# A change to a kernel

A Trainium2 kernel in raw Bass for eight cores. Each change is traced through the code before it is run; then its result is given, and at the end why.

## The inputs

From the reference program:

~~~python
D_MODEL = 1024
BATCH = 8
SEQ = 2048
DEPTH = 2
MEM_LEN = 256
XA_HEADS = 4
XA_HEAD_DIM = D_MODEL // XA_HEADS
D_FF = 2816
FOURIER_WIDTH = D_MODEL // 2
FOURIER_GROUPS = 4
FOURIER_GC = FOURIER_WIDTH // FOURIER_GROUPS
CONV_WIDTH = D_MODEL // 2
CONV_GROUPS = 4
CONV_GC = CONV_WIDTH // CONV_GROUPS
CONFORMER_K = 31
EVEN_IN = FOURIER_WIDTH + 2 * CONV_WIDTH
EVEN_MIX = FOURIER_WIDTH + CONV_WIDTH
SHORT_WIDTH = D_MODEL
SHORT_K = 3
N_EVEN = (DEPTH + 1) // 2
N_ODD = DEPTH // 2
N_NORMS = 8
EPS = 1e-6
HALF = 0.5
kernel_name = "hybrid_fourier_conformer_shortconv_encoder"
def setup_inputs(seed: int = 0) -> dict:
    key = jax.random.key(seed)
    ks = jax.random.split(key, 24)
    f32 = jnp.float32
    def nrm(k, shape, fan_in):
        return jax.random.normal(k, shape, f32) * (fan_in ** -0.5)
    def gain(k, shape):
        return 1.0 + 0.05 * jax.random.normal(k, shape, f32)
    def bias(k, shape):
        return 0.02 * jax.random.normal(k, shape, f32)
    return {
        "x": jax.random.normal(ks[0], (BATCH, SEQ, D_MODEL), f32),
        "mem": jax.random.normal(ks[1], (BATCH, MEM_LEN, D_MODEL), f32),
        "norm_g": gain(ks[2], (DEPTH, N_NORMS, D_MODEL)),
        "mem_norm_g": gain(ks[3], (DEPTH, D_MODEL)),
        "ffn_w_gate": nrm(ks[4], (DEPTH, 2, D_MODEL, D_FF), D_MODEL),
        "ffn_w_up": nrm(ks[5], (DEPTH, 2, D_MODEL, D_FF), D_MODEL),
        "ffn_w_down": nrm(ks[6], (DEPTH, 2, D_FF, D_MODEL), D_FF),
        "xa_wq": nrm(ks[7], (DEPTH, D_MODEL, D_MODEL), D_MODEL),
        "xa_wkv": nrm(ks[8], (DEPTH, D_MODEL, 2 * D_MODEL), D_MODEL),
        "xa_wo": nrm(ks[9], (DEPTH, D_MODEL, D_MODEL), D_MODEL),
        "ev_w_in": nrm(ks[10], (N_EVEN, D_MODEL, EVEN_IN), D_MODEL),
        "ev_fourier_w": nrm(ks[11], (N_EVEN, FOURIER_GROUPS, FOURIER_GC, FOURIER_GC), FOURIER_GC),
        "ev_dw_w": nrm(ks[12], (N_EVEN, CONFORMER_K, CONV_WIDTH), CONFORMER_K),
        "ev_dw_b": bias(ks[13], (N_EVEN, CONV_WIDTH)),
        "ev_gn_g": gain(ks[14], (N_EVEN, CONV_WIDTH)),
        "ev_gn_b": bias(ks[15], (N_EVEN, CONV_WIDTH)),
        "ev_w_out": nrm(ks[16], (N_EVEN, EVEN_MIX, D_MODEL), EVEN_MIX),
        "od_w_in": nrm(ks[17], (N_ODD, D_MODEL, 3 * SHORT_WIDTH), D_MODEL),
        "od_conv_w": nrm(ks[18], (N_ODD, SHORT_K, SHORT_WIDTH), SHORT_K),
        "od_w_out": nrm(ks[19], (N_ODD, SHORT_WIDTH, D_MODEL), SHORT_WIDTH),
    }
~~~

## The kernel

This version passes the check below. Parts that the changes do not touch are left out, as marked.

~~~python
import numpy as np
import concourse.bass as bass
import concourse.mybir as mybir
from concourse.bass_utils import run_bass_kernel_spmd
F32 = mybir.dt.float32
BF16 = mybir.dt.bfloat16
AF = mybir.ActivationFunctionType
ALU = mybir.AluOpType
AX = mybir.AxisListType
D = 1024
S = 2048
DFF = 2816
NJ = DFF // 128
MEM = 256
L = 2
TB = 512
NT = S // 128
# ... lines 18 to 25 left out
OFF_X = 0
# ... lines 27 to 38 left out
OFF_IDM = OFF_ONES + 256 + 64
# ... lines 40 to 59 left out
    for s_ in range(4):
# ... lines 61 to 139 left out
        self.h = nc.alloc_semaphore("s_" + name)
        self.n = 0
        self.at = {}
        self.before = before.at if before else {}
# ... lines 144 to 157 left out
    def wait_ge(self, sem, value):
        if self.got.get(sem.h, 0) < value:
            self.got[sem.h] = value
            self.e.wait_ge(sem.h, value)
# ... lines 162 to 166 left out
        self.before = before.at if before else {}
# ... lines 168 to 205 left out
        for hf in range(2):
# ... lines 207 to 226 left out
        for hf in range(2):
# ... lines 228 to 230 left out
def build(before=None):
# ... lines 232 to 242 left out
    def sb(name, off, shape, dt):
        return nc.alloc_sbuf_tensor_at(name, [128] + list(shape), dt, offset=SB_BASE + off)
    def ar(name, off, shape, dt):
        assert off + int(np.prod(shape)) * (2 if dt == BF16 else 4) <= ARENA_BYTES, name
        return sb(name, OFF_ARENA + off, shape, dt)
# ... lines 248 to 264 left out
    IDM = sb("idm_sb", OFF_IDM, [128], BF16)
# ... lines 266 to 268 left out
    SM = sb("sm", OFF_ONES + 256, [16], F32)
    PP = [nc.alloc_psum_tensor("pp%d" % i, [128, 2 * TB], F32) for i in range(4)]
    P = [PP[b // 2][:, (b % 2) * TB:(b % 2 + 1) * TB] for b in range(8)]
    XN = ar("XN", A_XN, [S // 32, 8, 32], BF16)
    XA = ar("XA", A_XN, [NT, 8, 128], BF16)
    TR = sb("TR", OFF_X + 37888, [D], BF16)
    TRA = ar("TRA", 116736, [D], BF16)
    H = ar("H", A_H, [NJ, 1024], BF16)
    WD = ar("WD", A_WD, [NJ, D], BF16)
    PNL = [[ar("PNL0_%d" % i, 114688 + i * 2048, [D], BF16) for i in range(2)], [ar("PNL1", 94208, [D], BF16)]]
    PTL = [ar("PTL%d" % i, 118784 + i * 2048, [8, 128], BF16) for i in range(2)]
    YB = ar("YB", 32768, [4, S], BF16)
# ... lines 281 to 290 stand in the diff
    CB = ar("CB", 118784, [NCB], BF16)
    E5 = ar("E5", 122368, [4], BF16)
    FK = ar("FK", 122400, [4], BF16)
    VK = ar("VK", 122432, [4], BF16)
# ... lines 295 to 303 stand in the diff
    CE = ar("CE", 65536 + 4 * 5120, [8, 2], F32)
    BE = ar("BE", 65536 + 4 * 5120 + 1024, [8], F32)
# ... lines 306 to 312 stand in the diff
    VW = [[ar("VW0_%d" % i, 98304 + i * 2048, [D], BF16) for i in range(8)],
          [ar("VW1_%d" % i, 81920 + i * 2048 if i < 5 else 100352 + (i - 5) * 2048, [D], BF16) for i in range(8)]]
    PT = [[ar("PT%d_%d" % (k, i), (65536, 92160)[k] + i * 2048, [8, 128], BF16) for i in range(4)] for k in range(2)]
    PN = [[ar("PN%d_%d" % (k, i), (73728, 32768)[k] + i * 2048, [D], BF16) for i in range(2)] for k in range(2)]
# ... lines 317 to 323 left out
    mm = sem("mm")
# ... lines 325 to 337 left out
    xnt = sem("xnt")
# ... lines 339 to 345 left out
    conv1 = sem("conv")
# ... lines 347 to 351 left out
    scl = sem("scaled")
    yb = sem("yb")
# ... lines 354 to 366 left out
    bw = sem("turn_out")
# ... lines 368 to 376 left out
    bank = ring("bank", 8)
# ... lines 378 to 387 left out
    def tbs(tb):
        return slice(tb * TB, (tb + 1) * TB)
    def kk_(kk):
        return slice(kk * 128, (kk + 1) * 128)
# ... lines 392 to 413 left out
    def freed(e, w, n):
        fed[1] += n
        feed(e, w, fed[1] + NSLOT)
# ... lines 417 to 533 left out
    def tile_turn_pe(e, w, u, t, fixed):
        i = xring["x", u, t]
        w.wait_ge(idl, 16)
        w.wait_ge(xnt, xnt["x", u, t])
        if fixed:
            p = bank.take_pair_at(w, TURNS, ("xt", u, t), ca, ("xt", u, t))
        else:
            p = bank.take_pair(w, ("xt", u, t), ca, ("xt", u, t))
        for kk in range(8):
            ins = e.matmul(PP[p][:, kk_(kk)], lhsT=XNT[i][:, kk_(kk)], rhs=IDM[:, :], start=True, stop=True)
        ins.then_inc(mm.h, mm.tick("xt", u, t))
    def tile_turn_act(e, w, u, t):
        w.wait_ge(mm, mm["xt", u, t])
        if subs[u][0] == "att":
            out, src = XA[:, t, :, :], PP[bank["xt", u, t]][:, :].rearrange("p (k t) -> p k t", k=8)
        else:
            out, src = xn_tile(t), turned(bank["xt", u, t])
        e.activation(out=out, in_=src, func=AF.Copy).then_inc(ca.h, ca.tick("xt", u, t))
# ... lines 552 to 557 left out
    def sp_load(e, w, u, t):
        if subs[u][0] == "ffn":
            n = turn_no(u, t) - 6
            if n >= NT:
                k, tp = ffns[n // NT - 1], n % NT
                w.wait_ge(xs[tp], xs[tp][k, tp])
                w.wait_ge(xnt, xnt["x", k + 1, tp])
        if subs[u - 1][0] == "att":
            w.wait_ge(xnt, xnt["x", u, NT - 1])
            for tp in range(10, NT):
                w.wait_ge(xs[tp], xs[tp][u - 1, tp])
        if subs[u][0] == "mix":
            for tp in range(NT):
                w.wait_ge(xs[tp], xs[tp][u - 1, tp])
            w.wait_ge(xnt, xnt["x", u, NT - 1])
        if u == 0:
            src = xd
        else:
            src = xrd
            w.wait_ge(xs[t], xs[t][u - 1, t])
        e.dma_start(out=xtile(u, t), in_=src[tr(t), :]).then_inc(xl[t].h, xl[t].tick16(u, t))
# ... lines 579 to 602 left out
    def chain_act(e, w, u, t, t0, half):
        act_sq_post(e, w, u, t, half)
        if u + 1 < NU and t > t0 and not held_post(u, t):
            act_sq_pre(e, w, u + 1, t - 1)
# ... lines 607 to 695 left out
    def head_tiles(u, t):
        return (6 + 2 * t, 7 + 2 * t) if u == 0 and 1 <= t <= 4 else ()
# ... lines 698 to 726 left out
    def ffn_pe(e, w, u, l, f):
        for hf in range(2):
            for j in range(NJ):
# ... lines 730 to 733 left out
                quarter(e, b, g[:, 0:TB], part(lo(hf), 0), True).then_inc(mm.h, mm.tick("p1", u, hf, j))
# ... lines 735 to 737 left out
                quarter(e, c, up[:, 0:TB], sums(SA1), True).then_inc(mm.h, mm.tick("p5", u, hf, j))
                a = bank.take(w, ("a", u, hf, j), gate, (u, j, 2 * hf))
                quarter(e, a, g[:, TB:2 * TB], part(lo(hf), 4), True).then_inc(mm.h, mm.tick("p2", u, hf, j))
# ... lines 741 to 746 left out
                quarter(e, c, up[:, TB:2 * TB], sums(SA4), False).then_inc(mm.h, mm.tick("p3", u, hf, j))
# ... lines 748 to 753 left out
            for t in range(8 * hf, 8 * hf + 8):
                p = bank.take_pair(w, ("out", u, t), xres, (u, t))
                for nb in range(2):
                    for j in range(NJ):
                        w.wait_ge(prod, prod[u, j, t // 4])
                        w.wait_ge(wd[j], wd[j][u])
                        ins = e.matmul(P[2 * p + nb], lhsT=H[:, j, tr(t % 8)], rhs=WD[:, j, tbs(nb)], start=j == 0, stop=j == NJ - 1)
# ... lines 761 to 769 stand in the diff
    def silu_act(e, w, u, hf, j, second):
        tb = 2 * hf + second
# ... lines 772 to 777 left out
    def ffn_act(e, w, u):
# ... lines 779 to 781 left out
        for hf in range(2):
            for j in range(NJ):
                if j == 0 and after_att(u, hf):
                    act_sq_post(e, w, u - 1, NT - 1, False)
                    w.wait_ge(xnt, xnt["x", u, 9])
# ... lines 787 to 792 left out
                if u == 0 and hf == 1 and j == 0:
                    w.wait_ge(xnt, xnt["x", 0, NT - 1])
# ... lines 795 to 802 left out
                    w.wait_ge(prod, prod[u, j - 2, 2 * hf + 1])
# ... lines 804 to 812 stand in the diff
        return range(j - 1 + (j >= 9) + (j >= 15), j + (j >= 8) + (j >= 14)) if j < NJ - 1 else ()
    def ffn_pool(e, w, u, l, f):
        for hf in range(2):
# ... lines 816 to 834 left out
    def h1_dve(e, w, u, hf, j):
        tb = 2 * hf + 1
# ... lines 837 to 839 left out
        e.tensor_tensor(out=H[:, j, tbs(1)], in0=KU3[j % 2][:, :], in1=SS[s][:, :], op=ALU.mult).then_inc(prod.h, prod.tick(u, j, tb))
    def ffn_dve(e, w, u):
        for hf in range(2):
# ... lines 843 to 886 left out
        for hf in range(2):
# ... lines 888 to 913 left out
        for mt in range(2):
            e.dma_start(out=M32[l][:, mt, :], in_=memd[mt * 128:(mt + 1) * 128, :]).then_inc(ml[mt].h, ml[mt].tick16(l))
        e.dma_start(out=MGT[l][:, :], in_=gtd[L * 8 + l:L * 8 + l + 1, :].partition_broadcast(128)).then_inc(mg.h, mg.tick16(l))
    def norm_act(e, w, l, mt):
        w.wait_ge(ml[mt], ml[mt][l])
        square_sum(e, w, M32[l][:, mt, :], 4 * NT + 48 + 4 * mt, 1.0 / 32.0, ("m", l, mt))
    def norm_pool(e, w, l, mt):
        pool_rstd(e, w, ("m", l, mt), 4 * NT + 48 + 4 * mt, EPS)
    def norm_dve(e, w, l, mt):
        w.wait_ge(rstd, rstd["m", l, mt])
        w.wait_ge(mg, mg[l])
        i = xring.take(w, ("m", l, mt))
        xring.until[i] = (mm, ("mt", l, mt))
        e.scalar_tensor_tensor(out=XNT[i][:, :], in0=M32[l][:, mt, :], scalar=st(4 * NT + 48 + 4 * mt + 1), in1=MGT[l][:, :],
                               op0=ALU.mult, op1=ALU.mult).then_inc(xnt.h, xnt.tick("m", l, mt))
# ... lines 929 to 935 left out
    def rows_act(e, w, l, mt):
        w.wait_ge(mm, mm["mt", l, mt])
        e.activation(out=MNT[l][:, :, tr(mt)], in_=PP[bank["mt", l, mt]][:, :].rearrange("p (k t) -> p k t", k=8), func=AF.Copy).then_inc(
            ca.h, ca.tick("mt", l, mt))
    def kv_pe(e, w, l, c):
        wt = panel(w, ("lin", "xa_wkv", l, c))
        for mt in range(2):
# ... lines 943 to 972 left out
        for nb in range(2):
# ... lines 974 to 978 left out
    def values_act(e, w, l, h, mt):
        w.wait_ge(mm, mm["vw", l, h, mt])
        e.activation(out=VW[l][2 * h + mt][:, :], in_=PP[bank["vw", l, h, mt]][:, :], func=AF.Copy, scale=1.0).then_inc(
# ... lines 982 to 997 left out
    def beside_act(e, w, u, l, t, second):
        if unit_of(t, second) is not None:
            unit_act(e, w, l, unit_of(t, second))
        if turn_of(t, second) is not None:
            tile_turn_act(e, w, u + 1, turn_of(t, second))
    def mixed_act(e, w, u, l):
        for t in range(NT + 1):
            if t >= 1:
                act_sq_post(e, w, u, t - 1, False)
                lead_act(e, w, u, l, t - 1)
            if t < NT:
                beside_act(e, w, u, l, t, 0)
            if t >= 2:
                act_sq_pre(e, w, u + 1, t - 2)
            if t < NT:
                beside_act(e, w, u, l, t, 1)
    def lead_act(e, w, u, l, t):
        for s_ in range(LEAD[l]):
            if t == LEAD_AT[s_]:
                exps_act(e, w, u + 1, s_)
            if t == LEAD_AT[s_] + 2:
                probs_act(e, w, u + 1, l, s_)
    def lead_pe(e, w, u, l, t):
        for s_ in range(LEAD[l]):
            if t == LEAD_AT[s_]:
                scores_of_pe(e, w, u + 1, l, s_)
            if t == LEAD_AT[s_] + 2:
                probs_pe(e, w, u + 1, l, s_)
    def lead_dve(e, w, u, l, t):
        for s_ in range(LEAD[l]):
            if t == LEAD_AT[s_]:
                maxima_dve(e, w, u + 1, s_)
            if t == LEAD_AT[s_] + 1:
                probs_dve(e, w, u + 1, l, s_)
    def glu_pe(e, w, u, k, tb):
        wg = panel(w, ("lin", "ev_w_in", 0, 8 + k))
        wv = panel(w, ("lin", "ev_w_in", 0, 4 + k))
        xn_ready(w, u, 4 * tb, 4 * tb + 4)
        b = bank.take(w, ("g", u, k, tb), gate, (u, k, tb))
        group(e, P[b], [(wg[:, kk_(kk)], XN[:, 16 * tb:16 * tb + 16, kk, :]) for kk in range(8)]).then_inc(mm.h, mm.tick("g", u, k, tb))
        b = bank.take(w, ("u", u, k, tb), prod, (u, k, tb))
        group(e, P[b], [(wv[:, kk_(kk)], XN[:, 16 * tb:16 * tb + 16, kk, :]) for kk in range(8)]).then_inc(mm.h, mm.tick("u", u, k, tb))
# ... lines 1040 to 1046 left out
    def glu_dve(e, w, u, k, tb):
# ... lines 1048 to 1052 left out
        e.tensor_tensor(out=CC[:, 16 + tb * TB:16 + (tb + 1) * TB], in0=P[bank["u", u, k, tb]], in1=SS[s][:, :],
                        op=ALU.mult).then_inc(prod.h, prod.tick(u, k, tb))
    def blocks_dve(e, w, u, k, hf):
# ... lines 1056 to 1058 left out
        if k >= 2:
            w.wait_ge(mm, mm["cv", k - 2, 3])
        e.transpose(out=XT[:, k % 2, m0:m1, :].rearrange("p m c -> p (m c)"), in_=CC[:, m0 * 32:m1 * 32]).then_inc(blk.h, blk.tick(k, hf))
    def spread_dve(e, w, k, h):
        pnl = panel(w, ("tz", k, h))
        w.wait_ge(edge, edge["tz"])
        if k:
            w.wait_ge(mm, mm["cv", k - 1, 2 * h + 1])
        for s_ in range(4):
            q = slice(s_ * 32, s_ * 32 + 32)
            ins = e.tensor_copy(out=TZ[q, h, :, s_, :], in_=pnl[q, :].rearrange("p (k o) -> p k o", k=32))
        ins.then_inc(spread.h, spread.tick(k, h))
# ... lines 1071 to 1076 left out
    def fin_act(e, w, g, tb):
# ... lines 1078 to 1080 left out
        e.activation(out=UF[:, tbs(tb)], in_=P[bank["uf", g, tb]], func=AF.Copy, scale=1.0).then_inc(ca.h, ca.tick("uf", g, tb))
    def conv_pe(e, w, i, kb):
# ... lines 1083 to 1089 left out
        ins.then_inc(mm.h, mm.tick("cv", i, kb))
    def conv_act(e, w, i, kb):
        w.wait_ge(mm, mm["cv", i, kb])
        if i:
            w.wait_ge(conv1, conv1[i - 1])
        e.activation(out=YT[:, kb, :, :].rearrange("p b c -> p c b"), in_=P[bank["cv", i, kb]].rearrange("p (c b) -> p c b", c=8),
                     func=AF.Copy).then_inc(ca.h, ca.tick("cv", i, kb))
    def conv_dve(e, w, i, kb):
        w.wait_ge(mm, mm["cv", i, kb])
        if i:
            w.wait_ge(conv1, conv1[i - 1])
        e.tensor_copy(out=YT[:, kb, :, :].rearrange("p b c -> p c b"), in_=P[bank["cv", i, kb]].rearrange("p (c b) -> p c b", c=8)
                      ).then_inc(cd.h, cd.tick("cv", i, kb))
    def back_dve(e, w, i):
        w.wait_ge(ca, ca["cv", i, 2])
        w.wait_ge(cd, cd["cv", i, 3])
        if i >= 2:
            w.wait_ge(yb, yb[i - 2, 1])
        e.transpose(out=C1[i % 2][:, :].rearrange("p (b q c) -> p b q c", q=4, c=8),
                    in_=YT[:, :, :, :].rearrange("p q b c -> p b q c")).then_inc(conv1.h, conv1.tick(i))
    def bias_act(e, w, i):
        w.wait_ge(conv1, conv1[i])
# ... lines 1112 to 1116 left out
    def centre_pe(e, w, i):
        w.wait_ge(ones, ones["mean"])
        w.wait_ge(convb, convb[i])
        for tb in range(4):
            b = bank.take(w, ("mu", i, tb), cen, (i, tb))
            e.matmul(P[b], lhsT=ONESC[:, :], rhs=C1B[:, tbs(tb)], start=True, stop=True).then_inc(mm.h, mm.tick("mu", i, tb))
    def centre_dve(e, w, i):
        w.wait_ge(cfl, 16)
        w.wait_ge(conv1, conv1[i])
        w.wait_ge(convb, convb[i])
        for tb in range(4):
            w.wait_ge(mm, mm["mu", i, tb])
            e.scalar_tensor_tensor(out=C1[i % 2][:, tbs(tb)], in0=C1[i % 2][:, tbs(tb)], scalar=CF[:, CF_DWB + i:CF_DWB + i + 1],
                                   in1=P[bank["mu", i, tb]], op0=ALU.add, op1=ALU.subtract).then_inc(cen.h, cen.tick(i, tb))
    def centre_act(e, w, i):
        for hf in range(2):
# ... lines 1133 to 1135 left out
    def scale_pe(e, w, i):
        for tb in range(4):
            w.wait_ge(cen2, cen2[i, tb // 2])
            b = bank.take(w, ("var", i, tb), lnv, (i, tb))
            e.matmul(P[b], lhsT=ONESC[:, :], rhs=C1B[:, tbs(tb)], start=True, stop=True).then_inc(mm.h, mm.tick("var", i, tb))
    def scale_act(e, w, i):
        if i:
            w.wait_ge(scl, scl[i - 1, 1])
        for hf in range(2):
            for tb in (2 * hf, 2 * hf + 1):
                w.wait_ge(mm, mm["var", i, tb])
                e.activation(out=SD[:, tbs(tb)], in_=P[bank["var", i, tb]], func=AF.Ln, bias=EPS).then_inc(lnv.h, lnv.tick(i, tb))
            w.wait_ge(lnv, lnv[i, 2 * hf + 1])
            half = SD[:, hf * 1024:hf * 1024 + 1024]
            e.activation(out=half, in_=half, func=AF.Exp, scale=-0.5).then_inc(dev.h, dev.tick(i, hf))
    def scale_dve(e, w, i):
        for hf in range(2):
# ... lines 1153 to 1159 left out
        for hf in range(2):
# ... lines 1161 to 1180 left out
    def middle_dve(e, w):
# ... lines 1182 to 1189 left out
        e.tensor_scalar(out=VK[:, :], in0=SM[:, 8:12], scalar1=float(1.0 / np.sqrt(float(S))), scalar2=None, op0=ALU.mult).then_inc(
# ... lines 1191 to 1195 left out
    def channel_pe(e, w, g):
# ... lines 1197 to 1199 left out
        for tt in range(4):
# ... lines 1201 to 1203 left out
            ins.then_inc(mm.h, mm.tick("ab", tt, g))
    def middle_pe(e, w):
        b = bank.take(w, ("ab5",), ca, ("ab5",))
        for g in range(4):
            ins = e.matmul(P[b][0:1, kk_(g)], lhsT=E5[:, g:g + 1], rhs=ccos, start=True, stop=True)
        ins.then_inc(mm.h, mm.tick("ab5"))
        b = bank.take(w, ("fk",), ca, ("fk",))
# ... lines 1211 to 1218 stand in the diff
        w.wait_ge(mm, mm["ab5"])
        e.activation(out=AB5[0:1, :, :].rearrange("p g c -> p (g c)"), in_=P[bank["ab5",]][0:1, :], func=AF.Copy).then_inc(ca.h, ca.tick("ab5"))
# ... lines 1221 to 1228 stand in the diff
        acc = []
# ... lines 1230 to 1232 left out
        for ki in range(2):
            kind = 2 * par + ki
            for ttp in range(2):
                wt = panel(w, ("dft", kind, ttp))
                for g in range(4):
                    for ti in range(2):
                        tt = 2 * ttp + ti
                        w.wait_ge(ca if by_act(tt) else cd, (ca if by_act(tt) else cd)["ab", tt, g])
# ... lines 1241 to 1244 left out
        if par == 0:
            w.wait_ge(ca, ca["ab5"])
            for g in range(4):
                e.matmul(P[acc[g]], lhsT=AB5[0:1, g, :], rhs=CB[0:1, CB_ALT:CB_ALT + TB], start=False, stop=True).then_inc(
# ... lines 1249 to 1279 left out
    def fourier_act(e, w, par):
        for g in range(4):
            w.wait_ge(mm, mm["ya", par, g, 0])
            e.activation(out=YA[:, g, par:H1:2], in_=P[bank["ya", par, g, 0]], func=AF.Copy).then_inc(ca.h, ca.tick("ya", par, g, 0))
    def fourier_dve(e, w, par):
        for g in range(4):
            w.wait_ge(mm, mm["ya", par, g, 1])
            b = bank["ya", par, g, 1]
            if par == 0:
                ins = e.tensor_copy(out=YA[:, g, H1 + 2:S:2], in_=P[b][:, TB - 1:0:-1])
            else:
                ins = e.tensor_copy(out=YA[:, g, H1 + 1:S:2], in_=P[b][:, TB - 1::-1])
            ins.then_inc(cd.h, cd.tick("ya", par, g, 1))
        if par == 0:
            w.wait_ge(mm, mm["yk"])
# ... lines 1295 to 1315 stand in the diff
            if tb == 1:
                centre_pe(e, w, 2)
        kvs_pe(e, w, l, 0, 2)
        scale_pe(e, w, 2)
        for tb in range(4):
# ... lines 1321 to 1325 left out
        for tb in range(4):
# ... lines 1327 to 1330 left out
        for tb in range(4):
# ... lines 1332 to 1345 left out
        for t in range(NT):
            p = bank.take_pair(w, ("out", u, t), xres, (u, t))
            for nb in range(2):
                beside_pe(e, w, u, l, t, nb)
                for n, kk in enumerate((4, 5, 6, 7, 0, 1, 2, 3)):
# ... lines 1351 to 1354 left out
                    else:
                        w.wait_ge(yb, yb[kk - 4, t // 8])
                        lhs = YB[:, kk - 4, tr(t)]
                    w.wait_ge(wo[kk], wo[kk][u])
                    ins = e.matmul(P[2 * p + nb], lhsT=lhs, rhs=WOE[kk][:, tbs(nb)], start=n == 0, stop=n == 7)
                ins.then_inc(mm.h, mm.tick("out", u, t, nb))
            lead_pe(e, w, u, l, t)
    def kvs_pe(e, w, l, c0, c1):
        for c in range(c0, c1):
            kv_pe(e, w, l, c)
    def kvs_act(e, w, l, c0, c1):
        for c in range(c0, c1):
            kv_act(e, w, l, c)
# ... lines 1368 to 1388 stand in the diff
            if k >= 2:
                centre_act(e, w, k - 2)
# ... lines 1391 to 1400 stand in the diff
        fin_act(e, w, 0, 2)
# ... lines 1402 to 1404 left out
        scale_act(e, w, 2)
# ... lines 1406 to 1414 left out
        for tb in range(4):
# ... lines 1416 to 1419 left out
        for tb in range(4):
# ... lines 1421 to 1435 left out
    def even_dve(e, w, u, l):
        tail_dve(e, w, u, 1, NT - 1)
        tail_dve(e, w, u, 3, NT - 1)
        glu_dve(e, w, u, 0, 0)
# ... lines 1440 to 1451 stand in the diff
            blocks_dve(e, w, u, k, 0)
            conv_dve(e, w, k - 1, 1)
            spread_dve(e, w, k, 0)
            if k >= 2:
                centre_dve(e, w, k - 2)
# ... lines 1457 to 1459 left out
            glu_dve(e, w, u, k, 3)
            blocks_dve(e, w, u, k, 1)
# ... lines 1462 to 1467 stand in the diff
        conv_dve(e, w, 3, 3)
# ... lines 1469 to 1476 stand in the diff
        channel_dve(e, w, 0)
# ... lines 1478 to 1483 left out
        seq_dve(e, w, 1)
        fourier_dve(e, w, 1)
        for t in range(NT):
            chain_dve(e, w, u, t, 0)
            lead_dve(e, w, u, l, t)
    def even_pool(e, w, u, l):
        tail_pool(e, w, u, 1, NT - 1)
        tail_pool(e, w, u, 3, NT - 1)
        w.wait_ge(mm, mm["out", u - 1, NT - 1, 1])
# ... lines 1493 to 1508 stand in the diff
    def even_sp(e, w, u, l):
        tail_sp(e, w, u, NT - 1)
        w.wait_ge(mm, mm["out", u - 1, NT - 1, 1])
        units_sp_prep(e, w, l)
# ... lines 1513 to 1529 stand in the diff
                w.wait_ge(mm, mm["vw", l, 3, 1])
                for tp in (14, 15):
                    sp_load(e, w, u, tp)
    HS = S // 2
    def odd_gated_pe(e, w, u, i, hf):
        wb = panel(w, ("lin", "od_w_in", 0, i), hf)
        for tb in (2 * hf, 2 * hf + 1):
            b = bank.take(w, ("b", i, tb), yo, (i, tb))
            group(e, P[b], [(wb[:, kk_(kk)], XN[:, 16 * tb:16 * tb + 16, kk, :]) for kk in range(8)]).then_inc(mm.h, mm.tick("b", i, tb))
        give(("lin", "od_w_in", 0, i), hf, "b", i, 2 * hf + 1)
    def odd_pe(e, w, u, l):
        for hf in range(2):
            for i in range(8):
                wc = panel(w, ("lin", "od_w_in", 0, 8 + i), hf)
# ... lines 1544 to 1550 stand in the diff
                        for mt in range(2):
                            norm_pe(e, w, l, mt)
                    b = bank.take(w, ("g", u, i, tb), gate, (u, i, tb))
                    group(e, P[b], [(wc[:, kk_(kk)], XN[:, 16 * tb:16 * tb + 16, kk, :]) for kk in range(8)]).then_inc(mm.h, mm.tick("g", u, i, tb))
                    b = bank.take(w, ("u", u, i, tb), prod, (u, i, tb))
                    group(e, P[b], [(wv[:, kk_(kk)], XN[:, 16 * tb:16 * tb + 16, kk, :]) for kk in range(8)]).then_inc(mm.h, mm.tick("u", u, i, tb))
# ... lines 1557 to 1565 left out
        for t in range(NT):
            p = bank.take_pair(w, ("out", u, t), xres, (u, t))
            for nb in range(2):
                beside_pe(e, w, u, l, t, nb)
                for kk in range(8):
                    w.wait_ge(yo, yo["last", kk] if t == 7 else yo[kk, t // 4])
                    w.wait_ge(wo[kk], wo[kk][u])
                    ins = e.matmul(P[2 * p + nb], lhsT=YO[:, kk, tr(t)], rhs=WOO[kk][:, tbs(nb)], start=kk == 0, stop=kk == 7)
                ins.then_inc(mm.h, mm.tick("out", u, t, nb))
            lead_pe(e, w, u, l, t)
    def odd_act(e, w, u, l):
        for hf in range(2):
# ... lines 1578 to 1584 stand in the diff
                    for mt in range(2):
                        rows_act(e, w, l, mt)
                for tb in (2 * hf, 2 * hf + 1):
# ... lines 1588 to 1591 left out
                    e.activation(out=SS[s][:, :], in_=P[bank["g", u, i, tb]], func=AF.Copy).then_inc(gate.h, gate.tick(u, i, tb))
# ... lines 1593 to 1596 left out
    def odd_conv_dve(e, w, u, i, hf):
        cv, tt = CV[i % 2], TT[i % 2]
        n = HS - 1 if hf == 0 else HS + 1
        w.wait_ge(cfl, 16)
        w.wait_ge(edge, edge["cv", i, hf])
# ... lines 1602 to 1608 left out
        for j in range(3):
            col = CF[:, CF_OD + i * 3 + j:CF_OD + i * 3 + j + 1]
            if j == 0:
                e.tensor_scalar(out=tt[:, 0:n], in0=cv[:, 0:n], scalar1=col, scalar2=None, op0=ALU.mult).then_inc(tap.h, tap.tick(i, hf, j))
# ... lines 1613 to 1616 left out
    def odd_gated_dve(e, w, u, i, hf):
        tt = TT[i % 2]
        w.wait_ge(tap, tap[i, hf, 2])
        for tb in (2 * hf, 2 * hf + 1):
# ... lines 1621 to 1631 left out
    def odd_dve(e, w, u, l):
        for hf in range(2):
            for i in range(8):
                if hf == 0 and i in (4, 5):
                    norm_dve(e, w, l, i - 4)
                cv = CV[i % 2]
# ... lines 1638 to 1641 left out
                if hf == 1:
                    e.tensor_copy(out=cv[:, 0:2], in_=CE[:, i, :]).then_inc(tap.h, tap.tick("in", i))
                for tb in (2 * hf, 2 * hf + 1):
# ... lines 1645 to 1650 left out
                    e.tensor_tensor(out=cv[:, o:o + TB], in0=P[bank["u", u, i, tb]], in1=SS[s][:, :], op=ALU.mult).then_inc(
                        prod.h, prod.tick(u, i, tb))
                if hf == 0:
                    w.wait_ge(prod, prod[u, i, 1])
                    e.tensor_copy(out=CE[:, i, :], in_=cv[:, HS - 1:HS + 1]).then_inc(tap.h, tap.tick("keep", i))
                odd_conv_dve(e, w, u, i, hf)
                if i:
                    odd_gated_dve(e, w, u, i - 1, hf)
            odd_gated_dve(e, w, u, 7, hf)
        for t in range(NT):
            chain_dve(e, w, u, t, 0)
            lead_dve(e, w, u, l, t)
    def odd_pool(e, w, u, l):
        tail_pool(e, w, u, 1, NT - 1)
        tail_pool(e, w, u, 3, NT - 1)
        w.wait_ge(mm, mm["out", u - 1, NT - 1, 1])
        for hf in range(2):
            for i in range(8):
# ... lines 1669 to 1677 left out
                e.memset(CV[i % 2][:, z:z + 1], 0.0).then_inc(edge.h, edge.tick("cv", i, hf))
# ... lines 1679 to 1688 left out
    def odd_sp(e, w, u, l):
# ... lines 1690 to 1693 left out
        for t in range(NT):
            sp_load(e, w, u, t)
        for t in range(NT):
            chain_sp(e, w, u, t, 0)
    SA = 4 * NT
    def heads(p):
        return PP[p][:, :].rearrange("p (h m) -> p h m", h=4)
    LEAD = (0, 0)
    LEAD_AT = (11, 13)
    def probs(l, t):
        return PNL[l][t][:, :] if t < LEAD[l] else PN[l][t % 2][:, :]
    def probs_turned(l, t):
        return PTL[t] if l == 0 and t < LEAD[l] else PT[l][t % 4]
    def scores_of_pe(e, w, u, l, s):
        p = bank.take_pair(w, ("sc", u, s), pn, (u, s))
        xn_ready(w, u, s, s + 1)
        for nb in range(2):
            for kd in range(8):
                w.wait_ge(ca, ca["aw", l, 2 * nb + 1, kd // 4])
                ins = e.matmul(P[2 * p + nb], lhsT=XA[:, s, kd, :], rhs=AW[l][:, kd, tbs(nb)], start=kd == 0, stop=kd == 7)
            ins.then_inc(mm.h, mm.tick("sc", u, s, nb))
    def probs_pe(e, w, u, l, t):
        w.wait_ge(pn, pn[u, t])
        p = bank.take_pair_at(w, TURNS, ("pt", u, t), ca, ("pt", u, t))
        for j in range(8):
            ins = e.matmul(PP[p][:, kk_(j)], lhsT=probs(l, t)[:, kk_(j)], rhs=IDM[:, :], start=True, stop=True)
        ins.then_inc(mm.h, mm.tick("pt", u, t))
    def probs_act(e, w, u, l, t):
        w.wait_ge(mm, mm["pt", u, t])
        if t >= (LEAD[l] if l == 0 else 0) + 4:
            w.wait_ge(mm, mm["out", u, t - 4, 1])
        e.activation(out=probs_turned(l, t)[:, :, :], in_=PP[bank["pt", u, t]][:, :].rearrange("p (j t) -> p j t", j=8), func=AF.Copy).then_inc(
            ca.h, ca.tick("pt", u, t))
    def late_turn(l, s):
        return 12 + s - LEAD[l] if s < LEAD[l] + 4 else None
    def out_pe(e, w, u, l, t):
        p = bank.take_pair(w, ("out", u, t), xres, (u, t))
        w.wait_ge(ca, ca["pt", u, t])
        for nb in range(2):
            for j in range(8):
# ... lines 1734 to 1752 stand in the diff
        p = bank["sc", u, s]
        w.wait_ge(rowmax, rowmax[u, s])
        for h in range(4):
# ... lines 1756 to 1765 stand in the diff
                act_sq_pre(e, w, u + 1, s - 4)
            if s < NT:
                exps_act(e, w, u, s)
            if LEAD[l] <= s - 1 < NT:
                probs_act(e, w, u, l, s - 1)
    def maxima_dve(e, w, u, s):
        c = SA + 12 * (s % 4)
        w.wait_ge(mm, mm["sc", u, s, 1])
        e.tensor_reduce(out=st(c, 4), in_=heads(bank["sc", u, s]), axis=AX.X, op=ALU.max, negate=True).then_inc(
            rowmax.h, rowmax.tick(u, s))
    def probs_dve(e, w, u, l, t):
        c = SA + 12 * (t % 4)
        p = bank["sc", u, t]
        w.wait_ge(expo, expo[u, t, 3])
        e.reciprocal(out=st(c + 8, 4), in_=st(c + 4, 4)).then_inc(rsum.h, rsum.tick(u, t))
        w.wait_ge(rsum, rsum[u, t])
        if t >= LEAD[l] + 2:
            w.wait_ge(mm, mm["pt", u, t - 2])
        rs = st(c + 8, 4).rearrange("p (a b) -> p a b", b=1).to_broadcast([128, 4, MEM])
        e.tensor_tensor(out=probs(l, t).rearrange("p (h m) -> p h m", h=4), in0=heads(p), in1=rs, op=ALU.mult).then_inc(
            pn.h, pn.tick(u, t))
    def att_dve(e, w, u, l):
        tail_dve(e, w, u, 1, NT - 1)
        for s in range(LEAD[l], NT + 2):
            if s == LEAD[l] + 1:
                tail_dve(e, w, u, 3, NT - 1)
            if LEAD[l] <= s - 1 < NT:
                probs_dve(e, w, u, l, s - 1)
            if 0 <= s - 5 < 11:
                dve_pre(e, w, u + 1, s - 5)
            if s == 16:
                half_sums_dve(e, w, u + 1, 0)
            if LEAD[l] <= s < NT:
                maxima_dve(e, w, u, s)
            if s == 17:
                col_sums_dve(e, w, u + 1, 0, 0)
            if 0 <= s - 3:
# ... lines 1803 to 1933 left out
~~~

## The check

Each version is built for the chip and then run in the instruction-level simulator with its race detector on. The run must end, and the outputs must be finite and agree with the reference within bounds. A version can fail by a data race, a semaphore race, a deadlock, NaN or inf, wrong values, a read of memory that it has not written, or a refusal by the build. The simulator fills memory that was never written with NaN and refuses most reads of bytes that still belong to an earlier tile.

## Change 1, to the kernel above

~~~diff
--- before.py
+++ after.py
@@ -281,10 +281,10 @@
     YA = ar("YA", 49152, [4, S], BF16)
     UF = ar("UF", 32768 + 12288, [S], BF16)
     FE = ar("FE", 49152, [4, 4, TB], BF16)
-    TZ = ar("TZ", 65536, [2, 32, 4, 32], BF16)
+    TZ = sb("TZ", OFF_X + 24576, [2, 32, 4, 32], BF16)
     WOE = [ar("WOE%d" % i, 65536 + i * 2048, [D], BF16) for i in range(8)]
     C1 = [ar("C1_%d" % i, 81920 + i * 8192, [S], F32) for i in range(2)]
-    AB = ar("AB", 81920, [4, 4, TB], BF16)
+    AB = ar("AB", 98304, [4, 4, TB], BF16)
     YT = ar("YT", 98304, [4, 64, 8], F32)
     SD = ar("SD", 106496, [S], F32)
     C1B = ar("C1B", 114688, [S], BF16)
@@ -295,9 +295,9 @@
     FB = [ar("FB%d" % i, 16384 + i * 4096, [4, TB], BF16) for i in range(2)]
     CC = sb("CC", OFF_X, [S + 32], BF16)
     XT = sb("XT", OFF_X + 4160, [2, 65, 32], BF16)
-    FDE = sb("FDE", OFF_X + 12480, [1025], F32)
-    FDO = sb("FDO", OFF_X + 16608, [1024], F32)
-    AB5 = sb("AB5", OFF_X + 24800, [4, 128], BF16)
+    FDE = sb("FDE", OFF_X + 4160, [1025], F32)
+    FDO = sb("FDO", OFF_X + 12480, [1024], F32)
+    AB5 = sb("AB5", OFF_X + 20672, [4, 128], BF16)
     YO = ar("YO", 32768, [8, S], BF16)
     CV = [ar("CV%d" % i, 65536 + i * 5120, [1028], F32) for i in range(2)]
     TT = [ar("TT%d" % i, 65536 + (2 + i) * 5120, [1028], F32) for i in range(2)]
@@ -306,7 +306,7 @@
     WOO = [ar("WOO%d" % i, 106496 + i * 2048, [D], BF16) for i in range(8)]
     M32 = [ar("M32_%d" % i, (81920, 92160)[i], [2, D], F32) for i in range(2)]
     MGT = [ar("MGT%d" % i, (90112, 100352)[i], [D], F32) for i in range(2)]
-    MNT = [sb("MNT0", OFF_X + 20704, [8, MEM], BF16), ar("MNT1", 88064, [8, MEM], BF16)]
+    MNT = [sb("MNT0", OFF_X + 16576, [8, MEM], BF16), ar("MNT1", 88064, [8, MEM], BF16)]
     KT = [sb("KT0", OFF_X + 14 * 4096, [8, MEM], BF16), ar("KT1", 92160, [8, MEM], BF16)]
     VT = [sb("VT0", OFF_X + 15 * 4096, [8, MEM], BF16), ar("VT1", 96256, [8, MEM], BF16)]
     AW = [ar("AW%d" % i, (81920, 65536)[i], [8, D], BF16) for i in range(2)]
@@ -761,9 +761,8 @@
                     ins.then_inc(mm.h, mm.tick("out", u, t, nb))
                     if t == 8 * hf and nb == 0:
                         p4_pe(e, w, u, hf, NJ - 1)
-                    if nb == 0:
-                        for h in head_tiles(u, t - 1):
-                            tile_turn_pe(e, w, 0, h, False)
+                for h in head_tiles(u, t - 1):
+                    tile_turn_pe(e, w, 0, h, False)
     def keep_act(e, w, name, dst, b, u, hf, j):
         w.wait_ge(mm, mm[{"p1": "p1", "p5": "p5", "u2": "p6", "u3": "p7"}[name], u, hf, j])
         e.activation(out=dst[:, :], in_=P[b], func=AF.Copy).then_inc(keep.h, keep.tick(name, u, hf, j))
@@ -804,9 +803,9 @@
                 keep_act(e, w, "u3", KU3[j % 2], b, u, hf, j)
             silu_act(e, w, u, hf, NJ - 1, 1)
             for t in range(8 * hf, 8 * hf + 8):
+                chain_act(e, w, u, t, 8 * hf, True)
                 for h in head_tiles(u, t - 1):
                     tile_turn_act(e, w, 0, h)
-                chain_act(e, w, u, t, 8 * hf, True)
                 for h in head_tiles(u, t):
                     act_sq_pre(e, w, 0, h)
     def down_rows(j):
@@ -1211,8 +1210,8 @@
         w.wait_ge(mid, mid["vk"])
         e.matmul(P[b][:, 0:4], lhsT=ccos, rhs=VK[:, :], start=True, stop=True).then_inc(mm.h, mm.tick("fk"))
     def channel_act(e, w, g):
-        w.wait_ge(yb, yb[3, 1])
         for tt in (0, 2):
+            w.wait_ge(conv1, conv1[3]) if tt == 0 else w.wait_ge(scl, scl[3, 1])
             w.wait_ge(mm, mm["ab", tt, g])
             e.activation(out=AB[:, tt, g, :], in_=P[bank["ab", tt, g]], func=AF.Copy, scale=1.0).then_inc(ca.h, ca.tick("ab", tt, g))
     def middle_act(e, w):
@@ -1221,8 +1220,8 @@
         w.wait_ge(mm, mm["fk"])
         e.activation(out=FK[:, :], in_=P[bank["fk",]][:, 0:4], func=AF.Copy).then_inc(ca.h, ca.tick("fk"))
     def channel_dve(e, w, g):
-        w.wait_ge(yb, yb[3, 1])
         for tt in (1, 3):
+            w.wait_ge(conv1, conv1[3]) if tt == 1 else w.wait_ge(scl, scl[3, 1])
             w.wait_ge(mm, mm["ab", tt, g])
             e.tensor_copy(out=AB[:, tt, g, :], in_=P[bank["ab", tt, g]]).then_inc(cd.h, cd.tick("ab", tt, g))
     def seq_pe(e, w, par):
@@ -1295,21 +1294,21 @@
             e.tensor_copy(out=YA[:, :, H1], in_=P[bank["yk",]][:, 0:4]).then_inc(cd.h, cd.tick("yk"))
     def even_pe(e, w, u, l):
         for tb in range(4):
-            if tb == 3:
-                for t in range(14, NT):
-                    tile_turn_pe(e, w, u, t, False)
+            if tb >= 2:
+                tile_turn_pe(e, w, u, 12 + tb, False)
             glu_pe(e, w, u, 0, tb)
         for k in (1, 2, 3):
             for tb in range(4):
-                if k == 1 and tb == 2:
+                if k == 2 and tb == 0:
                     for mt in range(2):
                         norm_pe(e, w, l, mt)
                 glu_pe(e, w, u, k, tb)
                 conv_pe(e, w, k - 1, tb)
                 if k >= 2 and tb == 1:
                     centre_pe(e, w, k - 2)
-            if k >= 2:
-                scale_pe(e, w, k - 2)
+                if k == 3 and tb == 1:
+                    scale_pe(e, w, 0)
+        scale_pe(e, w, 1)
         for tb in range(4):
             fin_pe(e, w, 0, tb)
             conv_pe(e, w, 3, tb)
@@ -1368,21 +1367,21 @@
     def even_act(e, w, u, l):
         tail_act(e, w, u, 1, NT - 1)
         for tb in range(4):
-            if tb == 3:
-                for t in range(14, NT):
-                    tile_turn_act(e, w, u, t)
-                for mt in range(2):
-                    norm_act(e, w, l, mt)
+            if tb >= 2:
+                tile_turn_act(e, w, u, 12 + tb)
             glu_act(e, w, u, 0, tb)
         for k in (1, 2, 3):
             glu_act(e, w, u, k, 0)
             conv_act(e, w, k - 1, 0)
             if k >= 2:
                 bias_act(e, w, k - 2)
+            if k == 2:
+                for mt in range(2):
+                    rows_act(e, w, l, mt)
             glu_act(e, w, u, k, 1)
             if k == 1:
                 for mt in range(2):
-                    rows_act(e, w, l, mt)
+                    norm_act(e, w, l, mt)
             if k == 3:
                 scale_act(e, w, 0)
                 shift_act(e, w, 0)
@@ -1391,10 +1390,10 @@
             glu_act(e, w, u, k, 2)
             conv_act(e, w, k - 1, 2)
             glu_act(e, w, u, k, 3)
+        scale_act(e, w, 1)
         fin_act(e, w, 0, 0)
         conv_act(e, w, 3, 0)
         bias_act(e, w, 2)
-        scale_act(e, w, 1)
         fin_act(e, w, 0, 1)
         shift_act(e, w, 1)
         centre_act(e, w, 2)
@@ -1440,12 +1439,10 @@
         glu_dve(e, w, u, 0, 1)
         blocks_dve(e, w, u, 0, 0)
         glu_dve(e, w, u, 0, 2)
-        for mt in range(2):
-            norm_dve(e, w, l, mt)
+        for h in range(2):
+            spread_dve(e, w, 0, h)
         glu_dve(e, w, u, 0, 3)
         blocks_dve(e, w, u, 0, 1)
-        for h in range(2):
-            spread_dve(e, w, 0, h)
         for k in (1, 2, 3):
             glu_dve(e, w, u, k, 0)
             glu_dve(e, w, u, k, 1)
@@ -1462,6 +1459,9 @@
             conv_dve(e, w, k - 1, 3)
             spread_dve(e, w, k, 1)
             back_dve(e, w, k - 1)
+            if k == 1:
+                for mt in range(2):
+                    norm_dve(e, w, l, mt)
         conv_dve(e, w, 3, 1)
         scale_dve(e, w, 1)
         centre_dve(e, w, 2)
@@ -1469,8 +1469,8 @@
         back_dve(e, w, 3)
         fold_dve(e, w, 0)
         scale_dve(e, w, 2)
+        centre_dve(e, w, 3)
         fold_dve(e, w, 1)
-        centre_dve(e, w, 3)
         fold_dve(e, w, 2)
         scale_dve(e, w, 3)
         fold_dve(e, w, 3)
@@ -1493,16 +1493,16 @@
         e.dma_start(out=CB[:, :], in_=cbd).then_inc(cbl.h, 16)
         e.memset(CC[:, 0:16], 0.0).then_inc(edge.h, edge.tick("cc", 0))
         e.memset(CC[:, 16 + S:S + 32], 0.0).then_inc(edge.h, edge.tick("cc"))
+        w.wait_ge(bw, bw[u, 13])
         e.memset(TZ[:, :, :, :, :], 0.0).then_inc(edge.h, edge.tick("tz"))
         for i in range(4):
             e.memset(FE[:, 1, i, 0:1], 0.0).then_inc(edge.h, edge.tick("fe") if i == 3 else edge.tick("fe", i))
         for mt in range(2):
             norm_pool(e, w, l, mt)
-        freed(e, w, 36)
-        w.wait_ge(mm, mm["cv", 3, 3])
+        freed(e, w, 12)
         for c in range(8):
             rows(e, ("row", "ev_w_out", 0, c), WOE[c][:, :], wo[c], (u,))
-        freed(e, w, 8)
+        freed(e, w, 32)
         for t in range(NT):
             chain_pool(e, w, u, t, 0, False)
             units_pool(e, w, t)
@@ -1513,17 +1513,18 @@
         sp_tables(e, w, u)
         for t in range(NT):
             w.wait_ge(xs[t], xs[t][u - 1, t])
-        for t in range(7, 14):
+        for t in range(10, 14):
             sp_load(e, w, u, t)
         w.wait_ge(mm, mm["cv", 3, 3])
-        for t in range(3):
+        for t in (0, 6, 7, 8, 9):
             sp_load(e, w, u, t)
         w.wait_ge(fold_, fold_["all", 3])
-        for t in (3, 4):
+        for t in (1, 2, 3):
             sp_load(e, w, u, t)
+        w.wait_ge(mm, mm["kv", l, 15])
+        sp_load(e, w, u, 4)
         w.wait_ge(mm, mm["alt", 3])
-        for t in (5, 6):
-            sp_load(e, w, u, t)
+        sp_load(e, w, u, 5)
         for t in range(NT):
             chain_sp(e, w, u, t, 0)
             if t == 11:
@@ -1544,7 +1545,7 @@
                 wv = panel(w, ("lin", "od_w_in", 0, 16 + i), hf)
                 for tb in (2 * hf, 2 * hf + 1):
                     xn_ready(w, u, 4 * tb, 4 * tb + 4)
-                    if hf == 0 and i == 1 and tb == 0:
+                    if hf == 0 and i == 2 and tb == 0:
                         for t in range(14, NT):
                             tile_turn_pe(e, w, u, t, False)
                     if hf == 0 and i == 7 and tb == 0:
@@ -1578,7 +1579,7 @@
             for i in range(8):
                 if hf == 0 and i in (4, 5):
                     norm_act(e, w, l, i - 4)
-                if hf == 0 and i == 1:
+                if hf == 0 and i == 2:
                     for t in range(14, NT):
                         tile_turn_act(e, w, u, t)
                 if hf == 0 and i == 7:
@@ -1734,19 +1735,22 @@
                 w.wait_ge(ca, ca["vw", l, j // 2, j % 2])
                 ins = e.matmul(P[2 * p + nb], lhsT=probs_turned(l, t)[:, j, :], rhs=VW[l][j][:, tbs(nb)], start=j == 0, stop=j == 7)
             ins.then_inc(mm.h, mm.tick("out", u, t, nb))
+            if t == NT - 2 and nb == 0:
+                probs_pe(e, w, u, l, NT - 1)
     def att_pe(e, w, u, l):
-        for s in range(LEAD[l], NT + 2):
-            if late_turn(l, s) is not None:
-                tile_turn_pe(e, w, u, late_turn(l, s), True)
+        for s in range(NT + 2):
+            if s == 0:
+                tile_turn_pe(e, w, u, 12, True)
             if s < NT:
                 scores_of_pe(e, w, u, l, s)
-            early = s == LEAD[l] + 1
-            if early and s >= 2:
+            if s == 0:
+                tile_turn_pe(e, w, u, 13, True)
+            if 1 <= s < NT:
+                probs_pe(e, w, u, l, s - 1)
+            if s >= 2:
                 out_pe(e, w, u, l, s - 2)
-            if LEAD[l] <= s - 1 < NT:
-                probs_pe(e, w, u, l, s - 1)
-            if not early and s >= 2:
-                out_pe(e, w, u, l, s - 2)
+            if s in (2, 3):
+                tile_turn_pe(e, w, u, 12 + s, True)
         bank.held.clear()
     def exps_act(e, w, u, s):
         c = SA + 12 * (s % 4)
@@ -1756,10 +1760,12 @@
             sl = PP[p][:, h * MEM:(h + 1) * MEM]
             e.activation(out=sl, in_=sl, func=AF.Exp, bias=st(c + h), accum_out=st(c + 4 + h)).then_inc(expo.h, expo.tick(u, s, h))
     def att_act(e, w, u, l):
+        tile_turn_act(e, w, u, 12)
         tail_act(e, w, u, 1, NT - 1)
-        for s in range(LEAD[l], NT + 2):
-            if late_turn(l, s) is not None:
-                tile_turn_act(e, w, u, late_turn(l, s))
+        tile_turn_act(e, w, u, 13)
+        for s in range(NT + 2):
+            if s in (3, 4):
+                tile_turn_act(e, w, u, 11 + s)
             if 0 <= s - 3:
                 act_sq_post(e, w, u, s - 3, False)
             if 0 <= s - 4:
~~~

### Trace

1. The hunks in order.
   - TZ moves to OFF_X+24576, and AB to arena 98304.
   - FDE, FDO, AB5 and MNT0 move inside the x area.
   - FFN out loop: head turns move after both `nb`. ACT: head turns move after `chain_act`.
   - `channel_act`/`channel_dve`: `yb[3,1]` is replaced by `conv1[3]` and `scl[3,1]`.
   - `even_pe`: turns split over tb 2 and 3, `norm_pe` moves to k=2, `scale_pe` moves.
   - `even_act`: `norm_act` moves to k=1, `rows_act` to k=2, `scale_act(1)` earlier.
   - `even_dve`: `spread_dve(0)` earlier, `norm_dve` to the end of k=1, `centre_dve(3)` before `fold_dve(1)`.
   - `even_pool`: a `bw[u,13]` wait before the TZ memset, feed counts 12/32, and the `cv 3,3` wait dropped.
   - `even_sp`: x loads reordered.
   - `odd_*`: turns of 14 and 15 move to i=2.
   - `out_pe`/`att_*`: turn and probability order rewritten.

2. Where does TZ land? Its size is 2·32·4·32·2 = 16384 bytes, so it covers OFF_X+24576..40960, which is x tiles 6 to 9. TR (37888..39936) lies inside it, and the new `w.wait_ge(bw, bw[u, 13])` comes ahead of the memset. SP now loads 10..13 first, and 0 and 6..9 only after `mm["cv", 3, 3]`, the last PE read of TZ. Whether any stores of tiles 6..9 must be ordered before the memset stands in left-out lines.

3. Do the smaller x-area buffers collide?
   - CC covers 0..4160 and XT 4160..12480.
   - FDE covers 4160..8260, FDO 12480..16576, MNT0 16576..20672, and AB5 20672..21696.
   - FDE reuses XT. `fold_dve(0)` follows `back_dve(3)`, which waits `ca["cv",3,2]` and `cd["cv",3,3]`. Both follow the matmuls that read XT, so the reuse is ordered.
   - Tiles 1 to 3 load after `fold_["all",3]`. Tile 4, which holds FDO's tail and MNT0, loads after `mm["kv",l,15]`. Tile 5 loads after `mm["alt",3]`. These waits match the bytes.

4. AB at 98304 takes 4·4·512·2 = 16384 bytes, up to 114688, over YT (98304..106496) and SD (106496..114688). Each `tt` is 4096 bytes: tt 0 and 1 fall on YT, tt 2 and 3 on SD. The last read of YT is `back_dve(3)`, hence `conv1[3]` for tt 0 and 1. The last read of SD is the scale of i=3, hence `scl[3,1]` for tt 2 and 3. The split fits exactly.

5. WOE (65536..81920) no longer lies over TZ, so dropping the `cv 3,3` wait loses no TZ guard. Feed counts: 36+8 = 44 before and 12+32 = 44 now.

6. `norm_dve` now stands after `back_dve(e, w, k - 1)` under `if k == 1`. What lies under its operands? Here l=0, so `M32[0]` is `ar("M32_0", 81920, [2, D], F32)`, bytes 81920..90112. `C1[0]` is `ar("C1_0", 81920, [S], F32)`: 2048·4 = 8192 bytes, also 81920..90112. Neither address changes in the diff.
   - Before, DVE ran `norm_dve` for mt 0 and 1 ahead of k=1, so `M32[0]` was consumed before `back_dve(0)` wrote `C1[0]`.
   - After, DVE at k=1 runs ... `conv_dve(0,3)`, `spread_dve(1,1)`, `back_dve(0)`, `norm_dve(0)`, `norm_dve(1)`.
   - `back_dve(0)` has `out=C1[i % 2][:, :]` with i=0, which covers all 8192 bytes. `norm_dve(mt)` then has `in0=M32[l][:, mt, :]`, at 81920 for mt=0 and 86016 for mt=1. Both lie inside what was just written.

7. Could the layout index save it, with the even unit using `M32[1]`? The companions settle this: `MNT0` and `KT0` lie in the x area that the even unit loads around, and MNT1 at 88064 follows the odd unit's CV/TT/CE block. DEPTH is 2, so the even layer is l=0.

8. Does any wait order the read after the write? `norm_dve` waits `rstd["m", l, mt]`, `mg[l]` and whatever `xring.take` needs.
   - `rstd` comes from Pool after ACT's `norm_act`, which sits after `glu_act(1,1)`. That is before `conv_act(0,2)`, which `back_dve(0)` itself waits for through `ca`. So `rstd` may be met before `back_dve(0)` and says nothing of its completion.
   - `mg` is a DMA count.
   - `back_dve(0)` signals `conv1[0]`, and its printed waiters are `conv_act`/`conv_dve` at i=1, `bias_act(0)` and `centre_dve(0)`. All run at k=2 or later, and none is in `norm_dve`.
   - `xring.take` points at earlier slot readers such as `mm` turns; its body is left out.

   The Trainium skill's Vector page says the DRAIN after every DVE op does not make a same-engine read-after-write safe, and that AWS's compiler treats such a pair as needing a semaphore. The kernel waits in such places elsewhere: `w.wait_ge(rsum, rsum[u, t])` after a DVE reciprocal, and `conv1[i]` in `centre_dve`. Here it does not.

9. Were the M32 bytes reloaded after `back_dve(0)`? The DMA into M32 is waited by `norm_act` through `ml[mt]`, ahead of `conv_act(0,2)`. So the load is finished before `back_dve(0)` starts, and nothing writes the memory rows again. Even if DVE instructions ran strictly one after another, `norm_dve` would scale convolution output by the memory's rstd.

10. Remaining places.
    - MGT0 (90112..94208) lies under C1[1], first written by `back_dve(1)` at k=2; by then DVE has waited in `conv_dve(1, ...)` for matmuls that PE issues behind `norm_pe`, which waits for both `norm_dve`, so its contents survive.
    - `rows_act` and `norm_pe` at k=2 agree in order with `norm_dve` at the end of k=1, so no cycle shows there.
    - In `att_pe`, with LEAD (0,0), turns 12 to 15 are issued at s=0, 0, 2, 3. ACT takes 12 and 13 before its loop and 14 and 15 at s=3 and 4, in the same order. `probs_pe(NT-1)` is issued once, inside `out_pe(NT-2)`, since the loop covers only s-1 up to 14.

11. The certain fault is in steps 6 to 9: on every schedule `back_dve(0)` overwrites `M32[0]` just before `norm_dve` reads it, with no wait on `conv1[0]`. Two accesses to the same SBUF bytes without a completion order should be reported by the race detector at that read. The wrong cross-attention memory would be finite but far off. The forecast is a data race, with wrong values as the second possibility.

Verdict before the run: it fails with a data race (chance of passing: 4 in 100).

### Result

The version failed with a data race.

~~~text
RaceCondition: Single-core race (core 0)
READ(M32_0_139) without proper synchronization with prior op WRITE(C1_0_107) which is DVE instruction #529, but this READ is only synchronized with DVE instructions through #524.
Prior Instruction I-20090 : DVE StreamTranspose out=[dt.float32@C1_0_107_set:[[2048, 128], [1, 2048]]] in=[dt.float32@YT_110_set:[[2048, 128], [8, 64], [512, 4], [1, 8]]]  update:S[s_conv]++1
Current Instruction I-20094 : DVE TensorScalarPtr out=[dt.bfloat16@xnt2_70_set:[[1024, 128], [1, 1024]]] in=[dt.float32@M32_0_139_set:[[2048, 128], [1, 1024]], dt.float32@st_76_set+113:[[128, 128], [1, 1]], dt.float32@MGT0_141_set:[[1024, 128], [1, 1024]]] op0=AluOpType.mult reverse0=False op1=AluOpType.mult reverse1=False apply_transpose=False is_tensor_scalar_addr=False is_scalar_tensor_tensor=True is_tensor_tensor_scan=False negate_second_output=False  update:S[s_xnt]++1
~~~

## Trying a fix

Steps 6 to 9 found this fault: READ(M32_0_139) by DVE I-20094 is `norm_dve`, and WRITE(C1_0_107), #529, is `back_dve(0)`; synchronization reaches only #524. The reads must move ahead of that write; a late `conv1` wait would read overwritten data. Separately, `centre_pe(1)` needs `bias_act(1)` before `scale_pe(0)` reads `C1B`, so `scale_pe(0)` must go first.

~~~diff
--- before.py
+++ after.py
@@ -1307,5 +1307,5 @@
                 if k >= 2 and tb == 1:
                     centre_pe(e, w, k - 2)
-                if k == 3 and tb == 1:
+                if k == 3 and tb == 0:
                     scale_pe(e, w, 0)
         scale_pe(e, w, 1)
@@ -1459,8 +1459,9 @@
             conv_dve(e, w, k - 1, 3)
             spread_dve(e, w, k, 1)
-            back_dve(e, w, k - 1)
             if k == 1:
                 for mt in range(2):
                     norm_dve(e, w, l, mt)
+                w.wait_ge(xnt, xnt["m", l, 1])
+            back_dve(e, w, k - 1)
         conv_dve(e, w, 3, 1)
         scale_dve(e, w, 1)
~~~

Both norms now finish reading `M32[0]` before `back_dve(0)` writes there, and no wait in `norm_dve` depends on that write. At k=3, tb=0 the variance matmuls read `C1B` before `centre_pe(1)` needs its new contents. Their four banks stay occupied until `scale_act(0)`, which needs only `glu_pe(3, 1)` beyond them, so no bank cycle appears. The reordered attention and x loads have not yet been exercised and carry most of the risk. Chance of passing: 72 in 100.

The patched version passed the check.

The run confirms that the patched version passes; it was not run on a chip. Moving `norm_dve` cures the overwrite. The message does not show the `C1B` fault: that cause guesses at `bias_act`'s left-out body, and the `scale_pe(0)` move was not tested alone. It gives up one step of that move. "must move ahead" is too strong, since separate bytes would also do. "needs only `glu_pe(3, 1)`" is false: `bias_act(1)` stands earlier on ACT and waits `conv1[1]`.

## Why change 1 failed

Where two names cover the same bytes, the reads of one must be complete before the other is written, and a wait that comes after the overwrite brings nothing back. The allocations of `M32[0]` and `C1[0]` set that rule here. In the passing kernel both `norm_dve` calls stood ahead of the `k` loop, so the memory rows were consumed before the first `back_dve`.

A chip would read wrong values too (not run): the transpose goes first on VectorE's in-order queue, so the memory rows are overwritten before they are read, save for any tail that the read reaches before the write lands.

The trace in hindsight. The forecast was right, by the true cause. Steps 6 and 8 decided it: the shared bytes with the new queue order, and the missing wait.

Step 2 left the stores of tiles 6 to 9 to left-out lines; step 8 left the body of `xring.take` open, and the message settles that it gave no cover. Step 7 leaned on the companion buffers for l = 0; the message's name M32_0 settles it. The patched version keeps the TZ, AB and FDE moves of steps 2 to 4, so its pass covers them under this check. Step 1 lists the `scale_pe` move, but no step weighs it against `C1B`; no run shows whether the place that change 1 gave `scale_pe(0)` was a fault.

To carry over. When a read is moved later on its own engine's queue, list every name allocated over the same bytes and check that no write under another name now comes between the write of the data and this read, and that a semaphore wait or an explicit drain orders the read and that other write.
